# A change to a kernel

A Trainium2 kernel in Tile. Each change is traced through the code before it is run; then its result is given, and at the end why.

## The inputs

From the reference program:

~~~python
D_MODEL = 1024
BATCH = 1
SEQ = 1024
DEPTH = 1
N_META = 16
CHUNK = 128
PAD = CHUNK - N_META
HEAD_DIM = 64
SB_HEADS = 4
SB_W = SB_HEADS * HEAD_DIM
SSD_HEADS = 8
SSD_W = SSD_HEADS * HEAD_DIM
SSD_GROUPS = 2
SSD_STATE = 128
SSD_CONV = 4
SSD_CONV_DIM = SSD_W + 2 * SSD_GROUPS * SSD_STATE
HG_HEADS = 4
HG_DK = 64
HG_DV = 64
HG_W = HG_HEADS * HG_DV
D_MIX = SB_W + SSD_W + HG_W
D_FF = 4 * D_MODEL
EPS = 1e-6
TINY = 1e-30
IN_SIZES = (SB_W, SB_W, SB_W,
            SSD_W, SSD_W, SSD_GROUPS * SSD_STATE, SSD_GROUPS * SSD_STATE, SSD_HEADS,
            HG_HEADS * HG_DK, HG_HEADS * HG_DK, HG_W, HG_W)
D_IN = 3 * SB_W + 2 * SSD_W + 2 * SSD_GROUPS * SSD_STATE + SSD_HEADS + 2 * HG_HEADS * HG_DK + 2 * HG_W
kernel_name = 'hymba_sb_ssd_hgrn2_block'
_first_inputs = setup_inputs
_narrow_inputs = setup_inputs
~~~

The reference program's inputs, by name, type and shape:

~~~text
x: float32 [1, 1024, 1024]
meta_tokens: float32 [16, 1024]
hg_lb_logits: float32 [1, 256]
norm_mix_w: float32 [1, 1024]
w_in: float32 [1, 1024, 3336]
sb_q_norm: float32 [1, 64]
sb_k_norm: float32 [1, 64]
sb_out_norm: float32 [1, 4, 64]
ssd_conv_w: float32 [1, 4, 1024]
ssd_conv_b: float32 [1, 1024]
ssd_dt_bias: float32 [1, 8]
ssd_A_log: float32 [1, 8]
ssd_D: float32 [1, 8]
ssd_norm_w: float32 [1, 2, 256]
hg_out_norm: float32 [1, 4, 64]
w_out: float32 [1, 1024, 1024]
norm_mlp_w: float32 [1, 1024]
w_up: float32 [1, 1024, 4096]
w_down: float32 [1, 4096, 1024]
~~~

## The kernel

This version passes the check below. Parts that the changes do not touch are left out, as marked.

~~~python
from contextlib import ExitStack
import concourse.bass as bass
import concourse.tile as tile
from concourse import mybir
from concourse.masks import make_identity
from concourse._compat import with_exitstack
F32 = mybir.dt.float32
F32R = mybir.dt.float32r
BF16 = mybir.dt.bfloat16
U8 = mybir.dt.uint8
AF = mybir.ActivationFunctionType
ALU = mybir.AluOpType
P = 128
D = 1024
KC = D // P
SEQ = 1024
NT = SEQ // P
NM = 16
L = SEQ + NM
G3 = L + 16
# ... lines 21 to 26 stand in the diff
C_QK = 0
C_V = 512
C_Z = 768
C_X = 1280
C_DT = 2304
C_Q = 2312
C_F = 2568
C_I = 2824
NV = 264
PIECES = ((0, NM + 2 * P), (NM + 2 * P, 3 * P), (NM + 5 * P, 3 * P))
LEVELS = (1, 2, 4, 8, 16, 32, 64)
MIXK = (0, 1, 6, 7, 2, 3, 4, 5)
TILES = [(0, NM)] + [(NM + i * P, P) for i in range(NT)]
ITR = (7, 0)
PRE = (24, 16, 24, 14, 22, 28)
# ... lines 42 to 48 stand in the diff
def outer(ap, shape):
    return ap.rearrange("p (o n) -> p o n", o=1).broadcast_to(shape)
@with_exitstack
def tile_hybrid_block(
    ctx: ExitStack,
    tc: tile.TileContext,
    x, meta, norm_mix_w, w_in, sb_q_norm, sb_k_norm, sb_out_norm,
    conv_w, conv_b, dt_bias, a_log, ssd_d, ssd_norm_w, hg_out_norm,
# ... lines 57 to 68 stand in the diff
        return i
    def queue(i):
        if fixed[0] and last[0] is not None:
            behind(i, last[0])
        last[0] = i
        return i
    def mm(*a, **k):
        return queue(nc.tensor.matmul(*a, **k))
    def tr(*a, **k):
# ... lines 78 to 83 stand in the diff
        cnt[0] += 1
        return pool.tile([P] + list(shape), dt, tag=tag, bufs=BUFS[tag], name=f"{tag}_{cnt[0]}")
    def const(shape, name, dt=F32):
        return pool.tile([P] + list(shape), dt, tag=name, bufs=1, name=name)
    def ps(tag):
        cnt[0] += 1
        return psp.tile([P, 512], F32, tag=tag, bufs=PBUFS[tag], name=f"{tag}_{cnt[0]}")
    def dram(shape, name):
        return drp.tile(list(shape), F32, name=name)
    w_in, w_out, w_up, w_down = w_in[0], w_out[0], w_up[0], w_down[0]
    xf, outf = x[0], out[0]
    dr_x = dram([8, P, L], "dr_x")
    dr_qf = dram([2, P, L], "dr_qf")
    dr_f = dram([2, P, L], "dr_f")
    dr_k = dram([2, P, L], "dr_k")
    dr_z = dram([SEQ, 512], "dr_z")
# ... lines 100 to 105 stand in the diff
        if lastcp[0] is not None:
            behind(i, lastcp[0])
    def rms_r(ss, m, n):
        G.tensor_scalar(ss[:m, :n], ss[:m, :n], 1.0, EPS, ALU.mult, ALU.add)
        rms_last[0] = G.tensor_tensor(ss[:m, :n], ss[:m, :n], mhalf[:m, :n], op=ALU.pow)
    rms_last = [None]
    def rms_tile(tag="rr"):
        return sb([8], tag)
    def gemm_steps(dst, lhs, rhs, ks=range(KC)):
        ops = [(k, a, b) for k in ks for a, b in ((0, 0), (0, 1), (1, 0))]
        for j, (k, a, b) in enumerate(ops):
            mm(dst, lhsT=lhs(k, a), rhs=rhs(k, b), start=(j == 0), stop=(j == len(ops) - 1))
            yield
    def run(steps):
        for _ in steps:
            pass
    def take(steps, n):
        for _ in range(n):
            if next(steps, True):
                break
    def gemm(*args, **kw):
        for _ in gemm_steps(*args, **kw):
            pass
    xts, wvs = {}, []
    def load_x(i):
        xt = sb([G3], "g3")[:, 0:D]
        SY.dma_start(xt[:TILES[i][1]], meta if i == 0 else xf[(i - 1) * P:i * P, :])
        xts[i] = xt
    def stage_wv(q):
        st = sb([512], "st" if q < 3 else "a4").rearrange("p (k n) -> p k n", n=256)
        SY.dma_start(st, w_in[q * 256:(q + 1) * 256, C_V:C_V + 256].rearrange("(k p) n -> p k n", p=P))
        wvs.extend([st[:, 0, :], st[:, 1, :]])
    rows = sb([512], "a3")
# ... lines 139 to 144 left out
    wdt = sb([72], "sm")[:, 0:64].rearrange("p (k n) -> p k n", n=8)
# ... lines 146 to 157 left out
    ident = const([P], "ident")
# ... lines 159 to 161 left out
    nwt = const([3, KC], "nwt")
    pt = ps("pa")
    tr(pt[:, 0:8], rows[0:8, 0:P], ident[0:8, 0:8])
    V.tensor_copy(nwt[:, 0, :], pt[:, 0:8])
# ... lines 166 to 168 left out
    rowsel = sb([512], "igt")[:, 0:P]
    mi = const([2, P], "mi", F32R)
    identr, smask = mi[:, 0], mi[:, 1]
    wqk = const([64], "wqk")
    dbc = const([4, 8], "dbc")[:, 0:3]
    cwb = const([8, 5], "cwb")
    def more_constants():
# ... lines 176 to 182 stand in the diff
            SY.dma_start(dbc[:, j, :], src.broadcast_to([P, 8]))
        pt = ps("pa")
        tr(pt[:, 0:24], rows[0:24, 0:P], ident[0:24, 0:24])
        V.tensor_copy(nwt[:, 1:3, :], pt[:, 8:24].rearrange("p (a k) -> p a k", k=KC))
        pt = ps("pa")
        for f in range(8):
            tr(pt[:, 5 * f:5 * f + 5], crow[0:5, f * P:(f + 1) * P], ident[0:5, 0:5])
        V.tensor_copy(cwb, pt[:, 0:40].rearrange("p (a k) -> p a k", k=5))
        V.tensor_copy(identr, ident)
        V.tensor_copy(ident4.rearrange("p (h t) -> p h t", t=P), outer(ident, [P, 4, P]))
# ... lines 193 to 195 left out
        V.scalar_tensor_tensor(wqk, wqk, 0.125, wk_[:, 0:64], ALU.mult, ALU.mult)
    def masks():
        G.memset(rowsel, 0.0)
        G.affine_select(rowsel, rowsel, pattern=[[0, P]], base=-127, channel_multiplier=1,
                        compare_op=ALU.not_equal, fill=1.0)
        tmp = sb([512], "a1")
# ... lines 202 to 205 left out
        hm = sb([7, 64], "a2")
# ... lines 207 to 215 left out
    hT = [[sb([4, L], "g1", F32R) for _ in range(2)] for _ in range(2)]
    def hx(k, a, c0, n):
        return hT[k // 4][a][:, k % 4, c0:c0 + n]
    def load_cols(c0, w):
        w.extend(sb([KC, 512], "g2", F32R) for _ in range(2))
        for k in range(KC):
            st = sb([512], "st")
# ... lines 223 to 225 left out
    xns = {}
    def in_norm(i):
        m = TILES[i][1]
        xt = xts[i]
        xn = sb([K4], "k4")[:, 0:D]
        r = rms_tile()
        after(A.activation(xn[:m], xt[:m], AF.Square, scale=D ** -0.5, accum_out=r[:m, 0:1]))
        rms_r(r, m, 1)
        V.tensor_scalar(xn[:m], xt[:m], r[:m, 0:1], None, ALU.mult)
        xns[i] = xn
    def in_tr(i, q):
        col, m = TILES[i]
        pt = ps("pa")
        for j in range(4):
            k = 4 * q + j
            tr(pt[:, j * P:j * P + m], xns[i][:m, k * P:(k + 1) * P], ident[:m, :m])
        src = pt.rearrange("p (k t) -> p k t", t=P)[:, :, 0:m]
        hi, lo = hT[q][0][:, :, col:col + m], hT[q][1][:, :, col:col + m]
        urgent[0] = A.copy(hi, src)
        V.tensor_tensor(lo, src, hi, op=ALU.subtract)
# ... lines 246 to 252 stand in the diff
        G.memset(t, 0.0)
    wv = [sb([KC, NV], t, F32R) for t in ("wsA", "wsB")]
    vt = [None, None]
    order = [1, 2, 0, 3, 4, 5, 6, 7, 8]
    wq = []
    def in_gemm(n, i):
        m = TILES[i][1]
        pv = ps(("mq", "pc")[n % 2])
        yield from tok_steps(pv[:m, :NV], i, wv, 0, NV)
        if i:
            j = (i - 1) // 4
            if vt[j] is None:
                vt[j] = sb([G3], "g3")[:, 0:D].rearrange("p (a b) -> p a b", b=256)
            A.copy(vt[j][:, (i - 1) % 4, :], pv[:m, 0:256])
# ... lines 267 to 272 left out
    fixed[0] = True
# ... lines 274 to 305 left out
    def decays():
        V.tensor_tensor(dtt, dtt, b9(dbc[:, 0, :]), op=ALU.add)
        e = sb([9, 8], "sm")
        V.scalar_tensor_tensor(e, dtt, -1.0, dtt, ALU.mult, ALU.max)
        A.activation(e, e, AF.Exp, scale=-1.0)
        u1 = sb([9, 8], "sm")
        V.tensor_scalar(u1, e, 1.0, None, ALU.add)
        lg = sb([9, 8], "sm")
        A.activation(lg, u1, AF.Ln)
        er = sb([9, 8], "sm")
        V.scalar_tensor_tensor(er, u1, -1.0, e, ALU.add, ALU.subtract)
        V.reciprocal(u1, u1)
        V.tensor_tensor(er, er, u1, op=ALU.mult)
        V.tensor_tensor(lg, lg, er, op=ALU.subtract)
        V.scalar_tensor_tensor(dtt, dtt, 0.0, lg, ALU.max, ALU.add)
        an = sb([8], "rr")
        A.activation(an, dbc[:, 1, :], AF.Exp)
        gt = sb([9, 8], "sm")
        V.scalar_tensor_tensor(gt, dtt, -1.0, b9(an), ALU.mult, ALU.mult)
        A.activation(gt, gt, AF.Exp)
        gz = sb([G3], "g3")
        gs = sb([G3], "g3")
        G.memset(gs[0:8], 0.0)
        V.memset(gz[0:8, L:L + 1], 0.0)
        for g0 in range(0, 9, 3):
            yield
            pt = ps("pa")
# ... lines 333 to 338 left out
            else:
                col = TILES[g0][0]
# ... lines 341 to 345 left out
        cw = sb([K4], "k4")
# ... lines 347 to 354 left out
        pt = ps("pa")
        for i, (col, m) in enumerate(TILES):
# ... lines 357 to 361 left out
        pt = ps("pa")
# ... lines 363 to 366 left out
    def load_blk(c0):
        w = sb([KC * NV], "wsA" if nblk[0] % 2 == 0 else "wsB", F32R)
# ... lines 369 to 371 left out
        for q in range(2):
            st = sb([512], "st").rearrange("p (k n) -> p k n", n=P)
# ... lines 374 to 381 left out
    def conv_piece(f, w, j):
        c0, n = PIECES[j]
        pu = ps("mf")[:, :n]
        yield from feat_steps(pu, w, c0, n)
        u = sb([CU], "cu")
# ... lines 387 to 393 left out
        a = sb([3 * P], "ca")[:, 0:n]
# ... lines 395 to 402 left out
    def fq_piece(p, wf, wq_, j):
        c0, n = PIECES[j]
        pf = ps("mf")[:, :n]
        yield from feat_steps(pf, wf, c0, n)
        fg = sb([3 * P], "ca")[:, 0:n]
        kg = sb([CU], "cu")[:, 0:n]
        A.activation(fg, pf, AF.Sigmoid)
        A.activation(kg, pf, AF.Sigmoid, scale=-1.0)
# ... lines 411 to 413 left out
        pq = ps("mf")[:, :n]
        yield from feat_steps(pq, wq_, c0, n)
        q = sb([CU], "cu")[:, 0:n]
        A.activation(q, pq, AF.Sigmoid)
        V.tensor_tensor(q, pq, q, op=ALU.mult)
        G.tensor_mul(fg, fg, q)
# ... lines 420 to 424 left out
        lateral.append((nfill[0], p, kg, i0, o0, ni))
    def fq_dots():
        _, p, kg, i0, o0, ni = lateral.pop(0)
        pd = ps("pa")
        for i in range(ni):
# ... lines 430 to 436 stand in the diff
        V.reduce_sum(r[:m, :nh], nf[:m, :nh], axis=mybir.AxisListType.X)
        rms_r(r, m, nh)
        V.tensor_tensor(nf[:m, :nh], sv, inner(r[:m, :nh], [m, nh, 64]), op=ALU.mult)
        return nf
    def stack(src, m, tag, bank):
        hl = sb([4, 2, 64], tag, F32R)
        A.copy(hl[:m, :, 0, :], src)
        V.tensor_tensor(hl[:m, :, 1, :], src, hl[:m, :, 0, :], op=ALU.subtract)
        pt = ps(bank)
        hf = hl.bitcast(F32)
        for h in range(4):
            tr(pt[:, h * P:h * P + m], hf[:m, h].rearrange("p a d -> p (a d)"), ident[:m, :m])
        return pt
    kT = [sb([G3], "g3", F32R) for _ in range(4)]
# ... lines 451 to 454 left out
        pq = ps("mq" if i else "pc")
# ... lines 456 to 462 left out
    def prep_b(i):
        col, m = TILES[i]
        nf = nfs[i]
        pt = stack(nf[:m, 4:8] if i else nf[:m, 0:4], m, "a3", "pc")
# ... lines 467 to 470 left out
        pt = stack(nf[:, 0:4], m, "a2", "mq")
        qh = sb([512], "a4" if i % 2 else "qb", F32R)
        ql = sb([512], "a5" if i % 2 else "f4", F32R)
# ... lines 474 to 479 left out
    def scores(i, h):
# ... lines 481 to 486 left out
        kp = sb([G3 if tag == "g3" else K4], tag)
        sg = sb([G3 if tag == "g3" else K4], tag)
        for j in range(npc):
            c0, c1 = cuts[j], cuts[j + 1]
            pz = ps("pa")
            last = j == npc - 1
# ... lines 493 to 505 left out
    def values(i, h, po, ahead):
        sg = sgs.pop((i, h))
        for g0 in range(0, i, 4):
            grp = range(g0, min(i, g0 + 4))
            pw = ps("pb")
            for j in grp:
                tr(pw[:, (j - g0) * P:(j - g0 + 1) * P], sg[:, NM + j * P:NM + (j + 1) * P], ident)
            wT = sb([512], "wT")
# ... lines 514 to 522 left out
        for _ in ahead:
            fill(HGAP)
        if h == 3:
            pw = ps("pb")
            tr(pw[:, 0:P], wm[i % 2].rearrange("p h s -> p (h s)"), ident)
            wT = sb([512], "wT")
            urgent[0] = A.copy(wT[:, 0:P], pw[:, 0:P])
            fill(VGAP)
            mm(po[:, 0:256], lhsT=wT[:, 0:P], rhs=vmb, start=False, stop=True)
    def z_tile(i):
        pz = ps("mf")
        yield from tok_steps(pz, i, wz, 0, 512)
        zs = sb([512], "igt")
        A.activation(zs, pz, AF.Sigmoid)
        V.tensor_tensor(zs, pz, zs, op=ALU.mult)
        SY.dma_start(dr_z[(i - 1) * P:i * P, :], zs)
    im, wz = [None], []
    def ig_steps(i, w):
# ... lines 541 to 547 stand in the diff
        yield from gemm_steps(pz, lambda k, a: hx(k, a, col, P), lambda k, a: w[a][k])
        zs = sb([512], "st")
        A.copy(zs[:, 0:256], pz[:, 0:256])
        A.activation(zs[:, 256:512], pz[:, 256:512], AF.Sigmoid)
        V.tensor_tensor(zs[:, 256:512], pz[:, 256:512], zs[:, 256:512], op=ALU.mult)
        SY.dma_start(dr_ig[(i - 1) * P:i * P, :], zs)
# ... lines 554 to 556 left out
    def under(steps, loads, first=0, gap=8):
        for n, _ in enumerate(steps):
            if n >= first and (n - first) % gap == 0:
                next(loads, None)
            yield
# ... lines 562 to 583 left out
    def load_wi():
        for k in range(KC):
# ... lines 586 to 588 left out
                wk = [sb([G3], "g3", F32R)[:, 0:D].rearrange("p (k n) -> p k n", n=512) for _ in range(2)]
            for a in range(2):
                wi[a].append(wk[a][:, k % 2, :])
            st = sb([512], "st")
# ... lines 593 to 616 left out
    fixed[0] = True
# ... lines 618 to 653 left out
            po = ps("pc")
# ... lines 655 to 661 left out
    KORDER = (4, 5, 6, 7, 0, 1, 2, 3)
    def load_wo(q):
        if q == 0:
            w = [sb([KC, 512], "g2", F32R) for _ in range(2)]
        else:
            w = [sb([4 * L], "g1", F32R)[:, 0:4096].rearrange("p (k n) -> p k n", n=512) for _ in range(2)]
        wo.append(w)
        sts = []
        if q == 1:
            for k in KORDER[::2]:
                st = sb([G3], "g3")[:, 0:D].rearrange("p (k n) -> p k n", n=512)
# ... lines 673 to 677 left out
                sts.append(sb([512], "st"))
# ... lines 679 to 682 left out
    sst = const([512], "sst")
    hst = const([2, 2, 64], "mi")
    def ssd_x(xb, m):
        pt = ps("pb")
        for j in range(4):
            tr(pt[:m, j * P:(j + 1) * P], xb[:, j, :m], ident)
        xt = sb([8, 64], "a1")
        A.copy(xt[:m].rearrange("p h d -> p (h d)"), pt[:m])
        return xt
    def ssd_b(xb, m):
        pb = ps("mq")
        for j in range(2):
            tr(pb[:m, j * P:(j + 1) * P], xb[:, 4 + j, :m], ident)
        bt = sb([CU], "cu")
# ... lines 697 to 699 left out
        xd = sb([8, 64], "a2")
        G.tensor_tensor(xd[:m], xt[:m], inner(dtt[:m, c, :], [m, 8, 64]), op=ALU.mult)
        xw = sb([8, 64], "a3")
# ... lines 703 to 705 left out
        pst = ps("mq")
# ... lines 707 to 710 left out
    def hg_levels(qb, kx, f4, S, levels, m):
        for b in levels:
# ... lines 713 to 717 left out
            if qb is not None:
                qv = qb.rearrange("p q (n t b) -> p q n t b", t=2, b=b)
                sv = S.rearrange("p q (n t b) -> p q n t b", t=2, b=b)
                pl = ps("pa")
                for p in range(2):
                    mm(pl[:, p * P:(p + 1) * P], lhsT=kx[:, p, :], rhs=qv[:, 2 * p:2 * p + 2, :, 1, :],
                       start=True, stop=True)
                lq = V.tensor_tensor(qv[:, :, :, 1, :], qv[:, :, :, 1, :],
                                     fv[:, :, :, 0, 0:1].broadcast_to([P, 4, n, b]), op=ALU.mult)
# ... lines 727 to 729 left out
                behind(lastcp[0], lq)
            lastkv[0] = G.tensor_tensor(kv[:, :, :, 0, :], kv[:, :, :, 0, :],
                                        f2[:, :, :, 1, 0:1].broadcast_to([P, 2, n, b]), op=ALU.mult)
            if 2 * b < m or qb is not None:
                G.tensor_tensor(fv[:, :, :, 0, 0], fv[:, :, :, 0, 0], fv[:, :, :, 1, 0], op=ALU.mult)
    def hg_tokens(kx, m):
# ... lines 736 to 742 stand in the diff
        pk = ps("pc")
        for p in range(2):
            mm(pk[:, p * P:(p + 1) * P], lhsT=kt[:m, p * P:(p + 1) * P], rhs=iv[:m, p * P:(p + 1) * P],
               start=True, stop=True)
        return pk.rearrange("p (q h d) -> p q h d", q=4, d=64)
    def halves(fn):
        for h in range(2):
            fn(slice(64 * h, 64 * h + 64), h)
    def meta_states(steps):
        xb = sb([K4], "k4")[:, 0:8 * NM].rearrange("p (f t) -> p f t", t=NM)
        SY.dma_start(xb, dr_x[:, :, 0:NM].rearrange("f p t -> p f t"))
        kx = sb([CU], "cu")[:, 0:256].rearrange("p (q t) -> p q t", t=P)
        SY.dma_start(kx[:, :, 0:NM], dr_k[:, :, 0:NM].rearrange("f p t -> p f t"))
        f4 = sb([4, P], "f4")
        for h in range(2):
            SY.dma_start(f4[:, h::2, 0:NM], dr_f[:, :, 0:NM].rearrange("f p t -> p f t"))
        hg_levels(None, kx, f4, None, (1, 2, 4, 8), NM)
        xt, bt = ssd_x(xb, NM), ssd_b(xb, NM)
        _, xw = ssd_scaled(xt, 0, NM)
        take(steps, 12)
        kt = hg_tokens(kx, NM)
        take(steps, 12)
        pst = ssd_state(bt, xw, NM)
        A.copy(sst, pst)
        take(steps, 8)
        pk = hg_kv(kt, im[0], NM)
# ... lines 769 to 775 stand in the diff
        xn = [sb([K4 if t == "k4" else w], t)[:, 0:w] for t in tags]
        r, r2 = rms_tile(), rms_tile()
        for j, t in enumerate(xn):
            after(A.activation(t, hh[:, j * w:(j + 1) * w], AF.Square, scale=D ** -0.5, accum_out=r[:, j:j + 1]))
        if len(xn) > 1:
            G.tensor_tensor(r[:, 0:1], r[:, 0:1], r[:, 1:2], op=ALU.add)
# ... lines 782 to 798 stand in the diff
        t0 = (c - 1) * P
        cs = slice(NM + t0, NM + t0 + P)
        mix = sb([KC * NV], "wsA" if c % 2 else "wsB", F32R)
        mix = mix[:, 0:2 * KC * P].rearrange("p (a k n) -> p a k n", a=2, n=P)
        mixes[c] = mix
        if c <= 2:
            if c == 1:
                hgt[1] = sb([4, P], "qb"), sb([4, P], "f4"), sb([4, P], "a5")
            else:
                qf = sb([G3], "g3")[:, 0:D].rearrange("p (a q t) -> p a q t", a=2, t=P)
                hgt[0] = qf[:, 0], qf[:, 1], sb([4, P], "wT")
            halves(lambda s, h: G.memset(hgt[c % 2][0][s, 1 - h::2, :], 0.0))
            G.memset(hgt[c % 2][2], 0.0)
        qb, f4, S = hgt[c % 2]
        halves(lambda s, h: SY.dma_start(qb[s, h::2, :], dr_qf[:, s, cs].rearrange("f p t -> p f t")))
        kx = sb([CU], "cu")[:, 0:256].rearrange("p (q t) -> p q t", t=P)
        SY.dma_start(kx, dr_k[:, :, cs].rearrange("f p t -> p f t"))
        for h in range(2):
            SY.dma_start(f4[:, h::2, :], dr_f[:, :, cs].rearrange("f p t -> p f t"))
        xb = sb([K4], "k4")[:, 0:D].rearrange("p (f t) -> p f t", t=P)
        SY.dma_start(xb, dr_x[:, :, cs].rearrange("f p t -> p f t"))
        dec = sb([K4], "k4")[:, 0:D].rearrange("p (h t) -> p h t", t=P)
        SY.dma_start(dec, dr_g[:, cs].rearrange("(o h) t -> o h t", o=1).broadcast_to([P, 8, P]))
        ig = sb([512], "igt")
# ... lines 823 to 829 stand in the diff
        y = sb([8, 64], "wT")
        yf = y.rearrange("p h d -> p (h d)")
        ot = sb([3 * P], "ca")[:, 0:256].rearrange("p (h d) -> p h d", d=64)
        for n, b in enumerate(LEVELS):
            hg_levels(qb, kx, f4, S, (b,), P)
            if n <= 1:
                dg = dec[:, 4 * n:4 * n + 4, :].rearrange("p h t -> p (h t)")
                behind(V.tensor_tensor_scan(dg, dg, ident4, 0.0, ALU.mult, ALU.add), lastcp[0])
            if n == 0:
                xt = ssd_x(xb, P)
            elif n == 1:
                bt = ssd_b(xb, P)
            elif n == 2:
                pc = ps("pb")
                for g in range(2):
                    mm(pc[:, g * P:(g + 1) * P], lhsT=xb[:, 4 + g, :], rhs=xb[:, 6 + g, :], start=True, stop=True)
                py = ps("mq")
# ... lines 847 to 852 left out
            elif n in (3, 4):
# ... lines 854 to 856 left out
                if n == 3:
                    behind(G.tensor_tensor(xt, xt, inner(dbc[:, 2, :], [P, 8, 64]), op=ALU.mult), lastkv[0])
                    if nc_:
                        xn = mlp_pre(nc_, ("k4",))
                else:
                    behind(G.tensor_tensor(y, y, xt, op=ALU.add), lastkv[0])
            if n == 5:
                behind(G.tensor_tensor(xw, xd, inner(cwt[:, c, 1, :], [P, 8, 64]), op=ALU.mult), lastkv[0])
            elif n == 6:
                behind(G.tensor_tensor(ot, ig[:, 0:256].rearrange("p (h d) -> p h d", d=64),
                                       inner(dtok[:, c - 1].rearrange("p a b -> p (a b)"), [P, 4, 64]),
                                       op=ALU.mult), lastkv[0])
            if n >= 5 and nc_:
                take(steps, 2)
                mlp_tr(nc_, xn, (n - 5,))
                take(steps, per - 2)
# ... lines 873 to 879 stand in the diff
        take(steps, 1)
        V.tensor_tensor(yf, py, yf, op=ALU.add)
        V.tensor_tensor(yf, yf, zt, op=ALU.mult)
        rs = rms_tile()
        for g in range(2):
            A.activation(xd[:, 4 * g:4 * g + 4, :], y[:, 4 * g:4 * g + 4, :], AF.Square, scale=256 ** -0.5,
                         accum_out=rs[:, g:g + 1])
        kt = hg_tokens(kx, P)
        po = ps("pc")
        G.tensor_scalar(qb[64:P, 0::2, :], qb[64:P, 1::2, :], 1.0, 0.0, ALU.mult, ALU.add)
        for q in range(4):
            if q % 2 == 0:
                mm(po[:, q * 64:(q + 2) * 64], lhsT=qb[:, q, :], rhs=hst[:, q // 2], start=True, stop=False)
            mm(po[:, q * 64:(q + 1) * 64], lhsT=S[:, q, :], rhs=ig[:, q * 64:(q + 1) * 64], start=False, stop=q % 2 == 1)
# ... lines 894 to 897 left out
        ro = rms_tile("ro")
        sq = sb([3 * P], "ca")[:, 0:256]
        A.activation(sq, otf, AF.Square, scale=64 ** -0.5)
# ... lines 901 to 909 left out
        s3 = sst.rearrange("p (h d) -> p h d", d=64)
        V.tensor_tensor(s3, s3, inner(tot[:, c - 1, :], [P, 8, 64]), op=ALU.mult)
        V.tensor_tensor(sst, pst, sst, op=ALU.add)
# ... lines 913 to 916 left out
        p2 = ps("pc")
        for j in range(2):
            tr(p2[:, j * P:(j + 1) * P], ob[:, j * P:(j + 1) * P], ident)
        pt = ps("mq")
# ... lines 921 to 928 left out
        urgent[0] = A.copy(mix[:, 0, 0:4, :], p4)
        V.tensor_tensor(mix[:, 1, 0:4, :], p4, mix[:, 0, 0:4, :], op=ALU.subtract)
        take(steps, 1000)
    def out_steps(c):
        t0 = (c - 1) * P
        mix = mixes[c]
        hh = sb([G3], "g3")[:, 0:D]
        SY.dma_start(hh, xf[t0:t0 + P, :])
        h2.append(hh)
        for q in range(2):
            pp = ps("mf")
            yield from gemm_steps(pp, lambda k, a: mix[:, a, k, :], lambda k, a: wo[q][a][:, k, :],
                                  ks=KORDER)
            V.tensor_tensor(hh[:, q * 512:(q + 1) * 512], pp, hh[:, q * 512:(q + 1) * 512], op=ALU.add)
# ... lines 943 to 991 stand in the diff
    first = ig_all(range(0, 4))
    take(first, 30)
    meta_states(first)
    run(first)
# ... lines 996 to 1052 stand in the diff
def kernel(**inputs):
    import numpy as _np
    import concourse.bacc as _bacc
    from concourse.bass_utils import run_bass_kernel_spmd as _run
    nc = _bacc.Bacc("TRN2", target_bir_lowering=False, num_devices=1)
    arrays, args = {}, []
    for name in _INS:
        a = _np.ascontiguousarray(inputs[name])
        arrays[f"in_{name}_dram"] = a
        args.append(nc.dram_tensor(f"in_{name}_dram", a.shape, mybir.dt.from_np(a.dtype), kind="ExternalInput").ap())
    args.append(nc.dram_tensor("out_0_dram", (1, SEQ, D), F32, kind="ExternalOutput").ap())
    with tile.TileContext(nc, schedule_with_timeline_sim=True) as tc:
        tile_hybrid_block(tc, *args)
    r = _run(nc, [arrays], core_ids=[0])
    return r.results[0]["out_0_dram"]
~~~

## The check

Each version is built for the chip and then run in the instruction-level simulator with its race detector on. The run must end, and the outputs must be finite and agree with the reference within bounds. A version can fail by a data race, a semaphore race, a deadlock, NaN or inf, wrong values, a read of memory that it has not written, or a refusal by the build. The simulator fills memory that was never written with NaN and refuses most reads of bytes that still belong to an earlier tile. Tile gives a tile its slot at its first write; tiles of one tag take their slots in the order in which the code first writes them, while other ready work may be reordered; a deadlock over slots is found when the kernel is built.

## Change 1, to the kernel above

~~~diff
--- before.py
+++ after.py
@@ -21,6 +21,7 @@
 K4 = L + 48
 CU = 3 * P + 4
 NF = 32
+NQ = NF // 2
 EPS = 1e-6
 TINY = 1e-30
 NEG = -1e30
@@ -42,7 +43,7 @@
 FILL = (0, 20, 24, 28, 16, 40, 40, 46, 46)
 SGAP, HGAP, VGAP, LOADGAP, BGAP, QGAP, WGAP = 1, 6, 9, 20, 8, 3, 12
 BUFS = dict(g1=4, g2=2, g3=8, wsA=1, wsB=1, k4=4, st=3, a1=1, a2=1, a3=1, a4=1, a5=1, qb=1, f4=1, wT=2,
-            igt=1, kt=1, ob=1, cu=3, ca=2, rr=6, ro=2, sm=4)
+            igt=1, cu=3, ca=2, rr=6, ro=2, sm=4, sst=1)
 PBUFS = dict(mf=2, mq=1, pa=2, pb=1, pc=2)
 def inner(ap, shape):
     return ap.rearrange("p (n o) -> p n o", o=1).broadcast_to(shape)
@@ -57,12 +58,26 @@
     w_out, norm_mlp_w, w_up, w_down, out,
 ):
     nc = tc.nc
-    V, A, G, SY = nc.vector, nc.scalar, nc.gpsimd, nc.sync
+    pinned = [False]
     fixed, last, lastkv, lastcp, urgent = [False], [None], [None], [None], [None]
     def behind(i, j):
         tc.add_manual_dep(i.ins, j.ins.name,
                           mybir.DependencyInfo(mybir.DependencyClass.NoSync, mybir.DependencyReason.DATA),
                           reason="issue order")
+    class Pinned:
+        def __init__(self, eng):
+            self.eng, self.last = eng, None
+        def __getattr__(self, name):
+            fn = getattr(self.eng, name)
+            def issue(*a, **k):
+                i = fn(*a, **k)
+                if pinned[0]:
+                    if self.last is not None:
+                        behind(i, self.last)
+                    self.last = i
+                return i
+            return issue
+    V, A, G, SY = (Pinned(e) for e in (nc.vector, nc.scalar, nc.gpsimd, nc.sync))
     def after(i):
         if urgent[0] is not None:
             behind(i, urgent[0])
@@ -78,6 +93,7 @@
         return queue(nc.tensor.transpose(*a, **k))
     pool = ctx.enter_context(tc.tile_pool(name="sb", bufs=1))
     psp = ctx.enter_context(tc.tile_pool(name="psp", bufs=1, space=bass.MemoryType.PSUM))
+    kto = pool.tile([P, 512], F32, tag="kto", bufs=1, name="kto")
     drp = ctx.enter_context(tc.tile_pool(name="drp", bufs=1, space=bass.MemoryType.DRAM))
     cnt = [0]
     def sb(shape, tag, dt=F32):
@@ -100,6 +116,9 @@
     dr_ig = dram([SEQ, 512], "dr_ig")
     dr_o = dram([SEQ, 256], "dr_o")
     dr_g = dram([8, L], "dr_g")
+    dr_h = dram([SEQ, D], "dr_h")
+    dr_u = dram([NF, P, SEQ], "dr_u")
+    dr_m = dram([NQ, P, 512], "dr_m")
     def split_scaled(src, hi, lo, sc):
         after(A.activation(hi, src, AF.Identity, scale=sc))
         i = V.scalar_tensor_tensor(lo, src, sc, hi, ALU.mult, ALU.subtract)
@@ -176,7 +195,7 @@
         crow = sb([K4], "k4")
         SY.dma_start(crow[0:4, 0:D], conv_w[0])
         SY.dma_start(crow[4:5, 0:D], conv_b)
-        wk_ = sb([256], "ob")
+        wk_ = kto[:, 256:512]
         SY.dma_start(wqk, sb_q_norm.broadcast_to([P, 64]))
         SY.dma_start(wk_[:, 0:64], sb_k_norm.broadcast_to([P, 64]))
         for j, src in enumerate((dt_bias, a_log, ssd_d)):
@@ -246,7 +265,7 @@
     def tok_steps(dst, i, w, n0, n1):
         col, m = TILES[i]
         return gemm_steps(dst, lambda k, a: hx(k, a, col, m), lambda k, a: w[a][:, k, n0:n1])
-    vmb = sb([256], "kt")
+    vmb = kto[:, 0:256]
     V.memset(vmb, 0.0)
     wm = [const([4, 32], f"wm{j}") for j in range(2)]
     for t in wm:
@@ -430,7 +449,7 @@
             mm(pd[:, 2 * i:2 * i + 2], lhsT=kg[:, o0 + i * P:o0 + (i + 1) * P], rhs=blk1, start=True, stop=True)
         V.tensor_copy(dtok[:, i0:i0 + ni, p, :], pd[:, 0:2 * ni].rearrange("p (a b) -> p a b", b=2))
     def head_norm(src, m, nh, tag="a1"):
-        nf = sb([8 if tag == "a1" else 4, 64], tag)
+        nf = sb([8, 64], tag) if tag == "a1" else kto[:, 256:512].rearrange("p (h d) -> p h d", d=64)
         sv = src[:m, :nh * 64].rearrange("p (h d) -> p h d", d=64)
         r = rms_tile("rr" if tag == "a1" else "ro")
         A.activation(nf[:m, :nh], sv, AF.Square, scale=64 ** -0.5)
@@ -541,7 +560,7 @@
         pz = ps("mf")
         if i == 0:
             gemm(pz[:NM, :256], lambda k, a: hx(k, a, 0, NM), lambda k, a: w[a][k][:, 0:256])
-            im[0] = sb([256], "ob")
+            im[0] = kto[:, 256:512]
             A.copy(im[0][:NM], pz[:NM, :256])
             return
         col = TILES[i][0]
@@ -736,7 +755,7 @@
         pt = ps("pc")
         for p in range(2):
             tr(pt[:m, p * P:(p + 1) * P], kx[:, p, :m], ident)
-        kt = sb([256], "kt")
+        kt = kto[:, 0:256]
         A.copy(kt[:m], pt[:m, 0:256])
         return kt
     def hg_kv(kt, iv, m):
@@ -769,7 +788,7 @@
         G.memset(hst, 0.0)
         halves(lambda s, h: V.tensor_copy(hst[s, :, h, :], pk[s, 0:2, h, :]))
     h2, mixes, hgt = [], {}, {}
-    hn, ups = [None, None], []
+    hn = []
     def mlp_pre(c, tags):
         hh = h2[c - 1]
         w = D // len(tags)
@@ -782,17 +801,20 @@
         rms_r(r, P, 1)
         for j, t in enumerate(xn):
             A.activation(t, hh[:, j * w:(j + 1) * w], AF.Identity, scale=r[:, 0:1])
+        SY.dma_start(dr_h[(c - 1) * P:c * P, :], hh)
         return xn
+    def mlp_banks(xn, q, tag):
+        pt = ps(tag)
+        w = D // len(xn)
+        for j in range(4):
+            col = (4 * q + j) * P
+            tr(pt[:, j * P:(j + 1) * P], xn[col // w][:, col % w:col % w + P], ident)
+        return pt.rearrange("p (k t) -> p k t", t=P)
     def mlp_tr(c, xn, qq=(0, 1), tag="mf"):
-        half, off = (c - 1) // 4, ((c - 1) % 4) * P
-        w = D // len(xn)
+        off = (c - 1) * P
         for q in qq:
-            pt = ps(tag)
-            for j in range(4):
-                col = (4 * q + j) * P
-                tr(pt[:, j * P:(j + 1) * P], xn[col // w][:, col % w:col % w + P], ident)
-            src = pt.rearrange("p (k t) -> p k t", t=P)
-            hi, lo = (hn[half][a][:, 4 * q:4 * q + 4, off:off + P] for a in range(2))
+            src = mlp_banks(xn, q, tag)
+            hi, lo = (hn[a][:, 4 * q:4 * q + 4, off:off + P] for a in range(2))
             urgent[0] = A.copy(hi, src)
             V.tensor_tensor(lo, src, hi, op=ALU.subtract)
     def chunk(c, steps, per):
@@ -823,7 +845,7 @@
         SY.dma_start(ig, dr_ig[t0:t0 + P, :])
         zt = sb([512], "a4")
         SY.dma_start(zt, dr_z[t0:t0 + P, :])
-        ob = sb([256], "ob")
+        ob = kto[:, 256:512]
         SY.dma_start(ob, dr_o[t0:t0 + P, :])
         nc_ = c - 2 if 3 <= c <= 6 else None
         xd, xw = sb([8, 64], "a2"), sb([8, 64], "a3")
@@ -873,7 +895,7 @@
             else:
                 take(steps, per)
         if c == 8:
-            ups.append(first_up())
+            first_up()
         py = ps("pb")
         for h in range(8):
             mm(py[:, h * 64:(h + 1) * 64], lhsT=dec[:, h, :], rhs=xd[:, h, :], start=True, stop=True)
@@ -943,49 +965,248 @@
     def ig_all(tiles):
         for i in tiles:
             yield from ig_steps(i, wi)
-    def load_up(c):
-        if c == 0:
-            t = [sb([K4], "k4", F32R)[:, 0:D].rearrange("p (k n) -> p k n", n=256) for _ in range(4)]
-            w = [[t[2 * (k // 4) + a][:, k % 4, :] for k in range(KC)] for a in range(2)]
+    S = {}
+    def split(hi, lo, src, lo_on=V):
+        A.copy(hi, src)
+        lo_on.tensor_tensor(lo, src, hi, op=ALU.subtract)
+    def pair_sums(j, xn):
+        cs = slice(j * P, (j + 1) * P)
+        b21 = mlp_banks(xn, 0, "pa")
+        t0 = sb([G3], "g3")[:, 0:D].rearrange("p (a k t) -> p a k t", a=2, t=P)
+        t1 = sb([G3], "g3")[:, 0:D].rearrange("p (a k t) -> p a k t", a=2, t=P)
+        c21, s1, c11, c12 = t0[:, 0], t0[:, 1], t1[:, 0], t1[:, 1]
+        A.copy(c21, b21)
+        G.tensor_tensor(c11, hn[0][:, 0:4, cs], hn[1][:, 0:4, cs], op=ALU.add)
+        yield
+        b22 = mlp_banks(xn, 1, "pc")
+        V.tensor_tensor(s1, b22, c21, op=ALU.add)
+        G.tensor_tensor(c21, c11, c21, op=ALU.subtract)
+        yield
+        def both(i, src, lo_on=V):
+            hi, lo = (S[i][a][:, :, cs] for a in range(2))
+            split(hi, lo, src, lo_on)
+        both("22", b22)
+        G.tensor_tensor(c12, hn[0][:, 4:8, cs], hn[1][:, 4:8, cs], op=ALU.add)
+        yield
+        both("s1", s1)
+        G.tensor_tensor(c11, s1, c11, op=ALU.subtract)
+        yield
+        both("s3", c21)
+        G.tensor_tensor(c12, c12, c11, op=ALU.subtract)
+        yield
+        both("s2", c11)
+        yield
+        both("s4", c12, G)
+        yield
+    def product(pp, w, x, start=False):
+        ops = [(k, a, b) for k in range(4) for a, b in ((0, 0), (0, 1), (1, 0))]
+        for n, (k, a, b) in enumerate(ops):
+            mm(pp, lhsT=w[:, a, k, :], rhs=x[b][:, k, :], start=start and n == 0, stop=n == 11,
+               skip_group_check=not start)
+            yield
+    lraw, lw, banks = {}, {}, {}
+    def left_load(q):
+        if q < NQ:
+            lraw[q] = sb([G3], "g3")[:, 0:D].rearrange("p (k n) -> p k n", n=P)
+            SY.dma_start(lraw[q], w_up[:, 2 * q * P:(2 * q + 1) * P].rearrange("(k p) n -> p k n", p=P))
+    def left_split(q, h):
+        t = sb([K4], "k4", F32R)[:, 0:D].rearrange("p (a k n) -> p a k n", a=2, n=P)
+        for k in range(4):
+            split_scaled(lraw[q][:, 4 * h + k, :], t[:, 0, k, :], t[:, 1, k, :], nwt[:, 1, 4 * h + k:4 * h + k + 1])
+        lw[q, h] = t
+    def left_prep(q, h):
+        if h == 0:
+            left_load(q + 1)
+        left_split(q, h)
+    def left_mm(q, h):
+        if h == 0:
+            banks[q] = ps(("mf", "pb", "mf", "mq")[q % 4])
+        yield from product(banks[q], lw[q, h], [hn[a][:, 4 * h:4 * h + 4] for a in range(2)], start=h == 0)
+    def left_post(q, h):
+        if h == 0:
+            t = sb([512], ("a1", "a3")[q % 2])
+            A.copy(t, banks[q])
+            SY.dma_start(dr_m[q], t)
         else:
-            t = sb([4 * L], "g1", F32R)[:, 0:4096].rearrange("p (a k n) -> p a k n", a=2, n=256)
-            w = [[t[:, a, k, :] for k in range(KC)] for a in range(2)]
-        for q in range(4):
-            st = sb([512], "st").rearrange("p (k n) -> p k n", n=256)
-            SY.dma_start(st, w_up[q * 256:(q + 1) * 256, c * 256:(c + 1) * 256].rearrange("(k p) n -> p k n", p=P))
-            for j in range(2):
-                k = 2 * q + j
-                split_scaled(st[:, j, :], w[0][k], w[1][k], nwt[:, 1, k:k + 1])
-        return w
-    def load_down(c):
-        w = sb([4 * L], "g1", F32R)[:, 0:4096].rearrange("p (f a n) -> p f a n", f=2, n=D)
-        for j in range(2):
-            for q in range(2):
-                st = sb([512], "st")
-                qs_ = slice(q * 512, (q + 1) * 512)
-                SY.dma_start(st, w_down[(2 * c + j) * P:(2 * c + j + 1) * P, qs_])
-                G.tensor_scalar(w[:, j, 0, qs_], st, 1.0, 0.0, ALU.mult, ALU.add)
-                V.tensor_tensor(w[:, j, 1, qs_], st, w[:, j, 0, qs_], op=ALU.subtract)
-        return w
-    us = {}
-    def up_steps(c, w, j, halves_=(0, 1)):
-        if (c, j) not in us:
-            if c % 2 == 0:
-                u = sb([KC * NV], "wsA" if j == 0 else "wsB", F32R)[:, 0:2048]
-                u = u.rearrange("p (h a n) -> p h a n", h=2, a=2)
-                us[c, j] = [u[:, 0], u[:, 1]]
+            t = sb([512], ("a4", "sst")[q % 2])
+            A.activation(t, banks[q], AF.Relu)
+            G.tensor_mul(t, t, t)
+            SY.dma_start(dr_u[2 * q, :, 0:512], t)
+    raw, m1s, t1s, t2s, ra, Rb, Sb, rw, mid = {}, {}, {}, {}, {}, {}, {}, {}, {}
+    ncs, NCS = [0], 3 * NQ
+    def quad_load(q):
+        raw[q] = []
+        for h in range(2):
+            t = sb([G3], "g3")[:, 0:D].rearrange("p (k n) -> p k n", n=256)
+            SY.dma_start(t, w_up[h * 512:(h + 1) * 512, q * 256:(q + 1) * 256].rearrange("(k p) n -> p k n", p=P))
+            raw[q].append(t)
+    def quad_scale(q, h):
+        for k in range(4):
+            A.mul(raw[q][h][:, k, :], raw[q][h][:, k, :], nwt[:, 1, 4 * h + k:4 * h + k + 1])
+    def half(q, h, j):
+        return raw[q][h][:, :, j * P:(j + 1) * P]
+    def sum_tile(n):
+        return sb([512], ("wT", "wT", "a5")[n % 3]).rearrange("p (k n) -> p k n", n=P)
+    def sum_1(q):
+        t1s[q] = sum_tile(2 * q)
+        G.tensor_tensor(t1s[q], half(q, 0, 1), half(q, 0, 0), op=ALU.subtract)
+    def sum_2(q):
+        t2s[q] = sum_tile(2 * q + 1)
+        G.tensor_tensor(t2s[q], half(q, 1, 1), t1s[q], op=ALU.subtract)
+        G.tensor_tensor(half(q, 0, 1), half(q, 1, 1), half(q, 0, 1), op=ALU.subtract)
+    def sum_4(q):
+        G.tensor_tensor(half(q, 1, 0), half(q, 1, 0), t2s[q], op=ALU.subtract)
+    def m1_load(q):
+        m1s[q] = sb([512], ("a1", "a3")[q % 2])
+        SY.dma_start(m1s[q], dr_m[q])
+    def c_tile():
+        ncs[0] += 1
+        n = NCS - ncs[0]
+        return sb([512], ("a4", "st")[n % 2] if n < 6 else ("a4", "st", "igt")[n % 3])
+    def keep_u(f, half_, src):
+        V.scalar_tensor_tensor(src, src, 0.0, src, ALU.max, ALU.mult)
+        SY.dma_start(dr_u[f, :, half_ * 512:(half_ + 1) * 512], src)
+    def right_prep(o, q):
+        src = {"R6": lambda: t2s[q], "S5": lambda: t1s[q], "R7": lambda: half(q, 0, 1), "S3": lambda: half(q, 1, 1),
+               "R4": lambda: half(q, 1, 0)}[o]()
+        t = sb([K4], "k4", F32R)[:, 0:D].rearrange("p (a k n) -> p a k n", a=2, n=P)
+        split(t[:, 0], t[:, 1], src)
+        rw[o, q] = t
+        if o == "R6":
+            sum_4(q)
+    def right_mm(o, q):
+        if o == "R6":
+            Rb[q] = ps("pa")
+        elif o == "S5":
+            Sb[q] = ps("pc")
+        yield from product(Sb[q] if o[0] == "S" else Rb[q], rw[o, q],
+                           S[{"R6": "s2", "S5": "s1", "R7": "s3", "S3": "s4", "R4": "22"}[o]], start=o in ("R6", "S5"))
+    def right_post(o, q):
+        if o == "R6":
+            ra[q] = sb([512], "st")
+            V.tensor_tensor(ra[q], Rb[q], m1s[q], op=ALU.add)
+        elif o == "R7":
+            c = c_tile()
+            V.tensor_tensor(c, Rb[q], m1s[q], op=ALU.add)
+            V.tensor_tensor(c, Sb[q], c, op=ALU.add)
+            keep_u(2 * q + 1, 1, c)
+        elif o == "S3":
+            c = c_tile()
+            V.tensor_tensor(c, Sb[q], ra[q], op=ALU.add)
+            keep_u(2 * q + 1, 0, c)
+        elif o == "R4":
+            c = c_tile()
+            V.tensor_tensor(c, Rb[q], m1s[q], op=ALU.add)
+            keep_u(2 * q, 1, c)
+    STEPS = [[(1, [0]), (2, [0, 1])], [(3, [0, 1, 2])]]
+    STEPS += [[(s % 4, list(range(s, s + 4)))] for s in range(13)]
+    STEPS += [[(1, [13, 14, 15])], [(2, [14, 15]), (3, [15])]]
+    acc, Tu, Su, Tr, Sr, slabs = {}, {}, {}, {}, {}, []
+    def acc_load(t):
+        acc[t] = sb([G3], "g3")[:, 0:D]
+        SY.dma_start(acc[t], dr_h[t * P:(t + 1) * P, :])
+    def t_unit(o, k):
+        n = 7 * (k % 4) + o
+        if n not in Tu:
+            i, j = divmod(n, 4)
+            if i >= len(slabs):
+                if i == 5:
+                    slabs.append([sb([KC * NV], t, F32R)[:, 0:2048].rearrange("p (u b n) -> p u b n", b=2, n=512)
+                                  for t in ("wsA", "wsB")])
+                else:
+                    tag = ("g1", "g1", "g2", "g1", "g2", None, "g1")[i]
+                    slabs.append(sb([4 * L] if tag == "g1" else [4096], tag, F32R)[:, 0:4096].rearrange(
+                        "p (u b n) -> p u b n", b=2, n=512))
+            s = slabs[i]
+            Tu[n] = s[j // 2][:, j % 2] if isinstance(s, list) else s[:, j]
+        return Tu[n]
+    def s_unit(o):
+        if o not in Su:
+            if o < 4:
+                t = sb([K4], "k4", F32R)[:, 0:D].rearrange("p (a k n) -> p a k n", a=2, n=P)
+                Su[o] = [t[:, 0], t[:, 1]]
             else:
-                us[c, j] = [sb([K4], "k4", F32R)[:, 0:1024].rearrange("p (a n) -> p a n", a=2) for _ in range(2)]
-        for half in halves_:
-            u = us[c, j][half]
-            pu = ps("mf")
-            yield from gemm_steps(pu, lambda k, a: w[a][k][:, j * P:(j + 1) * P], lambda k, a: hn[half][a][:, k, :])
-            sq = sb([512], "a2" if half == 0 else "a4")
-            ru = sb([512], "a1" if half == 0 else "a3")
-            A.activation(ru, pu, AF.Relu)
-            V.tensor_mul(sq, ru, ru)
-            A.copy(u[:, 0, :], sq)
-            V.tensor_tensor(u[:, 1, :], sq, u[:, 0, :], op=ALU.subtract)
+                Su[o] = [sb([512], t, F32R).rearrange("p (k n) -> p k n", n=P)
+                         for t in (("st", "st"), ("a1", "a3"), ("a4", "st"))[o - 4]]
+        return Su[o]
+    def t_load(b, k):
+        if k >= NQ:
+            return
+        if b not in Tr:
+            Tr[b] = kto if b == "12" else sb([512], {"11": "sst", "22": "qb", "21": "f4"}[b])
+        i, j = int(b[0]) - 1, int(b[1]) - 1
+        SY.dma_start(Tr[b], w_down[(2 * k + i) * P:(2 * k + i + 1) * P, j * 512:(j + 1) * 512])
+    def s_load(b, s):
+        if s >= len(STEPS):
+            return
+        if b not in Sr:
+            Sr[b] = sb([512], {"11": "wT", "12": "wT", "21": "a5", "22": "igt"}[b]).rearrange("p (k n) -> p k n", n=P)
+        i, j = int(b[0]) - 1, int(b[1]) - 1
+        n = 0
+        for t, ks in STEPS[s]:
+            src = dr_u[2 * ks[0] + j:2 * ks[-1] + j + 1:2, :, (t + 4 * i) * P:(t + 4 * i + 1) * P]
+            SY.dma_start(Sr[b][:, n:n + len(ks), :], src.rearrange("f p t -> p f t"))
+            n += len(ks)
+    TB = ("11", "11", "11", "22", "12", "21", "22")
+    SB_ = ("11", "21", "11", "21", "11", "12", "22")
+    def t_aux(j):
+        k, o = divmod(j, 7)
+        if k >= NQ:
+            return
+        u = t_unit(o, k)
+        split(u[:, 0], u[:, 1], Tr[TB[o]], G if k < 2 or o >= 4 else V)
+        x, y, z, w = (Tr[b] for b in ("11", "12", "22", "21"))
+        if o == 0:
+            G.tensor_tensor(x, y, x, op=ALU.subtract)
+        elif o == 1:
+            G.tensor_tensor(x, z, x, op=ALU.subtract)
+        elif o == 2:
+            G.tensor_tensor(y, z, y, op=ALU.subtract)
+        elif o == 3:
+            G.tensor_tensor(z, w, x, op=ALU.subtract)
+            t_load("11", k + 1)
+        else:
+            t_load(TB[o], k + 1)
+    def s_aux(s, o):
+        if s >= len(STEPS):
+            return
+        n = sum(len(ks) for _, ks in STEPS[s])
+        a, b, c, d = (Sr[i][:, 0:n] for i in ("11", "12", "21", "22"))
+        u = s_unit(o)
+        split(u[0][:, 0:n], u[1][:, 0:n], Sr[SB_[o]][:, 0:n])
+        if o == 0:
+            G.tensor_tensor(c, c, d, op=ALU.add)
+        elif o == 1:
+            G.tensor_tensor(a, c, a, op=ALU.subtract)
+        elif o == 2:
+            G.tensor_tensor(c, b, a, op=ALU.subtract)
+        elif o == 3:
+            G.tensor_tensor(a, d, a, op=ALU.subtract)
+        if o >= 3:
+            s_load(SB_[o], s + 1)
+    down_banks = {}
+    CHAIN = (("pa", 0, 0), ("pc", 1, 1), ("pa", 0, 1), ("pc", 0, 1), ("pa", 1, 1), ("mf", 0, 0), ("pa", 1, 0))
+    def down_mm(s, o):
+        n = 0
+        for t, ks in STEPS[s]:
+            tag = CHAIN[o][0]
+            start = o in (0, 1, 5)
+            if start:
+                down_banks[s, t, tag] = ps(tag)
+            pd = down_banks[s, t, tag]
+            ops = [(i, a, b) for i in range(len(ks)) for a, b in ((0, 0), (0, 1), (1, 0))]
+            for m, (i, a, b) in enumerate(ops):
+                mm(pd, lhsT=Su[o][a][:, n + i, :], rhs=t_unit(o, ks[i])[:, b, :], start=start and m == 0,
+                   stop=m == len(ops) - 1, skip_group_check=not start)
+                yield
+            n += len(ks)
+    def down_post(s, o):
+        tag, i, j = CHAIN[o]
+        for t, ks in STEPS[s]:
+            r, cs = t + 4 * i, slice(j * 512, (j + 1) * 512)
+            V.tensor_tensor(acc[r][:, cs], down_banks[s, t, tag], acc[r][:, cs], op=ALU.add)
+            if ks[-1] == NQ - 1 and o >= 3:
+                SY.dma_start(outf[r * P:(r + 1) * P, cs], acc[r][:, cs])
     fill(1000)
     for g in side:
         run(g)
@@ -996,57 +1217,104 @@
     wo0 = load_wo(0)
     chunk(1, under(ig_all(range(4, 9)), wo0, 0, WGAP), 15)
     run(wo0)
-    hn[0] = [sb([4 * L], "g1", F32R)[:, 0:4096].rearrange("p (k n) -> p k n", n=512) for _ in range(2)]
+    hn.extend(sb([4 * L], "g1", F32R)[:, 0:4096].rearrange("p (k n) -> p k n", n=512) for _ in range(2))
     wo1 = load_wo(1)
     for c in range(2, 8):
         chunk(c, under(out_steps(c - 1), wo1, 0, 5), 5)
     def first_up():
-        w = load_up(0)
         xns[5] = mlp_pre(5, ("qb", "f4"))
         xns[6] = mlp_pre(6, ("a5", "igt"))
-        return w
+        left_load(0)
+        left_load(1)
+        left_split(0, 0)
+        left_split(0, 1)
     def tail_steps():
         yield from out_steps(7)
-        yield from up_steps(0, ups[0], 0, (0,))
+        yield from left_mm(0, 0)
+        left_post(0, 0)
+        yield from left_mm(0, 1)
+        left_post(0, 1)
     chunk(8, tail_steps(), 5)
-    hn[1] = [sb([KC, 512], "g2", F32R) for _ in range(2)]
+    pinned[0] = True
+    xns[7] = mlp_pre(7, ("wT", "wT"))
+    ps0 = pair_sums(0, xns[5])
     t8 = out_steps(8)
-    take(t8, 30)
-    for c in (5, 6):
-        for q in range(2):
-            mlp_tr(c, xns[c], (q,), "pa")
-            take(t8, 4)
-    xns[7] = mlp_pre(7, ("wT", "wT"))
+    left_load(2)
+    take(t8, 24)
+    left_split(1, 0)
+    next(ps0)
     run(t8)
-    xns[8] = mlp_pre(8, ("qb", "f4"))
-    u1 = up_steps(0, ups[0], 1, (0,))
-    take(u1, 14)
-    mlp_tr(7, xns[7], (0,), "pa")
-    take(u1, 4)
-    mlp_tr(7, xns[7], (1,), "pa")
-    run(u1)
-    mlp_tr(8, xns[8], tag="pa")
-    fixed[0] = False
-    def down(c, wd, t):
-        half, off = t // 4, (t % 4) * P
-        for q in range(2):
-            qs_ = slice(q * 512, (q + 1) * 512)
-            pd = ps("pa" if q == 0 else "pc")
-            gemm(pd, lambda k, a: us[c, k][half][:, a, off:off + P], lambda k, a: wd[:, k, a, qs_], ks=range(2))
-            V.tensor_tensor(h2[t][:, qs_], pd, h2[t][:, qs_], op=ALU.add)
-            if c == NF // 2 - 1 and (q == 1 or t == NT - 1):
-                s0 = q * 512 if t == NT - 1 else 0
-                SY.dma_start(outf[t * P:(t + 1) * P, s0:(q + 1) * 512], h2[t][:, s0:(q + 1) * 512])
-    wu, wd = ups[0], load_down(0)
-    for c in range(NF // 2):
-        if c:
-            wu, wd = load_up(c), load_down(c)
+    next(ps0)
+    slab = lambda tag: sb([4 * L] if tag == "g1" else [4096], tag, F32R)[:, 0:4096].rearrange(
+        "p (a k n) -> p a k n", a=2, n=512)
+    for i, tag in (("s2", "g2"), ("s3", "g2"), ("22", "g1"), ("s1", "g1")):
+        t = slab(tag)
+        S[i] = [t[:, 0], t[:, 1]]
+    S["s4"] = [sb([KC * NV], t, F32R)[:, 0:2048].rearrange("p (k n) -> p k n", n=512) for t in ("wsA", "wsB")]
+    def background():
+        yield
+        xns[8] = mlp_pre(8, ("qb", "f4"))
+        yield
+        yield from ps0
+        for j in range(1, 4):
+            yield from pair_sums(j, xns[5 + j])
+    order_ = [("L", 0, 1)]
+    for q in range(2, NQ):
+        order_ += [("L", 0, q), ("L", 1, q - 1)]
+    order_ += [("L", 1, NQ - 1), ("R6", 0)]
+    for q in range(NQ - 2):
+        order_ += [("S5", q), ("R7", q), ("R6", q + 1), ("S3", q), ("R4", q)]
+    e, z = NQ - 2, NQ - 1
+    order_ += [("S5", e), ("R6", z), ("R7", e), ("S5", z), ("R7", z), ("S3", e), ("S3", z), ("R4", e), ("R4", z)]
+    D0 = len(order_)
+    order_ += [("D", s, o) for s in range(len(STEPS)) for o in range(7)]
+    at = {}
+    def when(i, fn, *args):
+        at.setdefault(max(0, i), []).append((fn, args))
+    for q in range(NQ):
+        i6 = order_.index(("R6", q))
+        when(i6 - 8, quad_load, q)
+        when(i6 - 5, quad_scale, q, 0)
+        when(i6 - 4, quad_scale, q, 1)
+        when(i6 - 4, sum_1, q)
+        when(i6 - 3, sum_2, q)
+        when(i6 - (1 if q == z else 2), m1_load, q)
+    for b in ("11", "12", "22", "21"):
+        when(D0 - 16, t_load, b, 0)
+    for b in ("21", "22", "11", "12"):
+        when(D0 - 8, s_load, b, 0)
+    for i, t in ((-10, 1), (-9, 5), (-8, 2), (-7, 6), (0, 3), (1, 7), (3, 0), (4, 4)):
+        when(D0 + i, acc_load, t)
+    for j in range(7 * NQ):
+        when(D0 + j - 12 - (j % 7 == 6), t_aux, j)
+    for s in range(len(STEPS)):
+        for o in range(7):
+            when(D0 + 7 * s + min(o, 5) - 3, s_aux, s, o)
+    def prep(i):
+        if i < D0:
+            it = order_[i]
+            if it[0] == "L":
+                if i:
+                    left_prep(it[2], it[1])
+            else:
+                right_prep(*it)
+    bg = background()
+    prep(1)
+    for i, it in enumerate(order_):
+        if i + 2 < len(order_):
+            prep(i + 2)
+        for fn, args in at.get(i, ()):
+            fn(*args)
+        if it[0] == "L":
+            run(left_mm(it[2], it[1]))
+            left_post(it[2], it[1])
+            next(bg, None)
+        elif it[0] == "D":
+            run(down_mm(it[1], it[2]))
+            down_post(it[1], it[2])
         else:
-            down(0, wd, 0)
-        for j in range(2):
-            run(up_steps(c, wu, j, (0, 1) if c else (1,)))
-        for t in range(0 if c else 1, NT):
-            down(c, wd, t)
+            run(right_mm(*it))
+            right_post(*it)
 _INS = ["x", "meta_tokens", "norm_mix_w", "w_in", "sb_q_norm", "sb_k_norm", "sb_out_norm",
         "ssd_conv_w", "ssd_conv_b", "ssd_dt_bias", "ssd_A_log", "ssd_D", "ssd_norm_w", "hg_out_norm",
         "w_out", "norm_mlp_w", "w_up", "w_down"]
~~~

### Trace

1. The diff, in order.
   - `NQ` = 16 is added. `BUFS` drops `kt`/`ob` and adds `sst=1`.
   - `Pinned` wraps V, A, G and SY. It chains each engine's instructions once `pinned[0]` is set.
   - One `kto` tile [P,512] replaces the `kt` and `ob` tiles, in `wk_`, `vmb`, `im`, `head_norm`, `hg_tokens` and `chunk`.
   - DRAM tiles `dr_h`, `dr_u`, `dr_m` are added, and `mlp_pre` stores `hh`.
   - `mlp_tr` is split into `mlp_banks`. `hn` becomes one pair, for tokens 0..511.
   - `load_up`, `load_down`, `up_steps` and `down` give way to a seven-product (Winograd) scheme for both MLP gemms, over tags g1, g2, g3, k4, ws*, st, a*, wT, igt, qb, f4, sst and banks mf, pb, mq, pa, pc.
   - The driver becomes `order_` with a table `at`.

2. `kto`. Does a later alias overwrite live data? Columns 0:256 hold `vmb`, then `kt`. Columns 256:512 hold `wk_`, then `nf`, then `im[0]`, then `ob`. The old tags had one slot each, and in the code these lifetimes are disjoint in code order: each is last read before the next is written. Accesses to one tile are ordered by tracked dependencies. `im[0]` is written by `take(first, 30)`, after `run(g)` over the sides, and `ob` is loaded in chunk 1 after `meta_states`. `Tr["12"] = kto` is first loaded at item 94, long after chunk 8. Space: 2048 bytes replace 1024 + 1024, so there is no growth. Closed.

3. Chunk 8. `first_up` makes `mlp_pre(6, ("a5", "igt"))` while `ig` is still to be read. Can this lock? `pinned[0]` is still False there, so those activations can wait while others issue. The removed version made the same allocation at the same point, and the store of `hh` needs no igt slot. k4 holds xb, dec and two left weights, 4 of 4. The new left steps start after the 48 steps of `out_steps(7)`. The levels take 35, then `first_up` runs, so `lw[0, 0]` exists before `left_mm`. `left_post(0,0)` takes a1 after `xt` died at n == 4. `left_post(0,1)` takes a4 after `zt` is read. Closed.

4. Algebra of up. A is x (token half, d half), B is w_up.
   - `pair_sums`: c21 = A21, s1 = A22+A21, then c21 = A11−A21 = S3. c11 = s1−A11 = S2, and c12 = A12−S2 = S4.
   - Weights: t1 = B12−B11, t2 = B22−t1, half(0,1) = B22−B12, half(1,0) = B21−t2.
   - R6 gives P6, and ra = P6+P1. R7 adds P7; with P5 and P1 that is C22, stored as (2q+1, half 1).
   - S3 makes P5+P3, plus ra, which is C12, stored as (2q+1, 0). R4 gives C21, stored as (2q, 1).
   - The left pass stores P1 in `dr_m`, then relu² of P1+P2 in (2q, 0).
   All four quarters are written and correct.

5. Algebra of down. Units on T: B11, T1, T2, B22, T3, B21, B21−T2. Units on S: A11, S1, S2, S4, S3, A12, A22. `a = d - a` gives A22−S2 = A11−A21. The pa bank holds P1, U2, U3, U3−P4. pc holds P5, then P5+P3. mf holds P2. The additions give C11 = P1+P2, C12 = U2+P5+P3, C22 = P5+U3, C21 = U3−P4. Stores at o ≥ 3 come after each quarter's last addition. STEPS gives t=1 the k 0, 1–4, 5–8, 9–12, 13–15. t=2 gets 0–1, 2–5, …, 14–15; t=3 gets 0–2, …, 11–14, 15; t=0 gets four fours. Each k is covered once.

6. PSUM. Does a read between groups spoil accumulation? Later products use `start=False` on the same bank. By the Trainium skill's PSUM page, VectorE/ScalarE accesses do not alter the written bits, so these add. The start matmul covers all 512 columns, and each open group has its own bank. pa holds R(q) and R(q+1). At the end Rb 14 and 15 fill pa, and Sb 14 and 15 fill pc. Step 0 of down has two t, hence 2 pa, 2 pc, 2 mf. Left banks rotate mf, pb, mf, mq with two open. Closed.

7. Indices. L items are 0..29 and R6(0) = 30. R6(q) = 28+5q for q ≥ 1; R6(14) = 98, R6(15) = 102, D0 = 110. Background needs 2 + 5 + 21 = 28 yields and 30 `next` calls come, so all S are written before item 30.

8. g3, 8 slots, all engines pinned. Can a load wait for a later release?
   - Item 25: lraw 14, 15, two pair tiles, raw 0 and 1 (4 tiles): 8.
   - Item 30: raw 0, 1, 2: 6.
   - Items 100..103: raw 13 was last read by `prep(100)` at item 98; raw 14, 15 are 4, plus four acc: 8.
   - Items 110..114 load four more acc after raw 14 and 15 are finished at 106 and 107: 8.
   It fits exactly, and no load needs a later release.

9. k4, 4 slots. At 107 the right weights 107, 108, 109 and Su[0] make 4. Su[1..3] at 108..110 each follow the matmuls that free one. Closed.

10. Small tags.
   - Sum tiles: t1s[14] is n=28 (wT), t2s[14] a5, t1s[15] wT, and t2s[15] wT at 99, after S5(14) was prepared in that item.
   - `s_load` at 102 takes wT, wT, a5 and igt, after `right_prep` of S5(15) in the same item. igt is no longer used by `c_tile`, since its last six calls use a4/st.
   - m1s: same-parity q+2 loads at R6+8, after R4(q) at R6+7. q=15 loads at 101, after R4(13) at 100.
   - Su[4] takes two st at 111, Su[5] and Su[6] take a1, a3, a4, st at 112, all after item 109.
   Closed.

11. T units. Unit (o,k) is written at D0+7k+o−12 and first read for k ≥ 4 at D0+7(k−1)+o, five items later. It is overwritten by k+4 at D0+7k+16+o, after its last read at D0+7k+14+o. For o=6 the write comes one item sooner, still one after. Slabs: g1 at 98 and 102 take the hn tiles, g2 at 106 follows S5/R7 uses of s2 and s3, g1 at 110 takes s1, ws at 117 takes s4, g1 at 122 takes "22". Every earlier reader is already issued.

12. S units: `s_aux(s, o)` at D0+7s+min(o,5)−3 lies after step s−1's use and before its own. `Sr["22"]` reloads at D0+7s+2 and is next read at D0+7s+4. `dr_u` reads for step 0 need only q 0 and 1; later ones come after the up phase. DRAM tiles are tracked.

13. Operands. G touches only SBUF, such as hn, c tiles, raw, Sr, Tr. V reads at most one PSUM tensor per instruction, as in `V.tensor_tensor(s1, b22, c21, ...)`. `S` in `chunk` is a local name. `Pinned` needs every call to return an instruction; the A.copy and tensor_tensor returns are used so elsewhere. `A.mul` with a [P,1] operand is new and its return is not shown. Whether hidden lines define another `split` or `half` is not shown either.

14. Weighing. No fault was found. The riskiest new accesses are the acc loads with exactly 8 g3 slots under pinned order, closed by `right_prep` for R4(13) at item 98, and T unit 6, overwritten one item after its last read. Numerical growth from seven-product sums is mild with hi/lo splitting. The forecast is a pass.

Verdict before the run: it passes the check (chance of passing: 83 in 100).

### Result

The version passed the check. It also gave the right result on a Trainium2 chip.

## Why change 1 passed

A near version deadlocked:

~~~text
DeadlockException: Deadlock detected!
Tile wT_1343_8882 (needed by I-8883, InstTensorTensor from kernel.py::73) is waiting for a slot of tag 'wT' of pool 'sb' (bufs=2); all of that tag's slots are held by wT_1328_8783, wT_1340_8860.
Tile a3_1348_8908 (needed by I-8909, InstDMACopy from kernel.py::73) is waiting for a slot of tag 'a3' of pool 'sb' (bufs=1); all of that tag's slots are held by a3_1318_8715.
If the tiles on a line above must be live at the same time, raise bufs= for their tag or give some of them another tag.
  line 1331, in kernel: with tile.TileContext(nc, schedule_with_timeline_sim=True) as tc:
~~~

From that version to this one (the hunks that bear on the fault; 3 others are left out):

~~~diff
--- before.py
+++ after.py
@@ -1265,5 +1266,5 @@
         order_ += [("S5", q), ("R7", q), ("R6", q + 1), ("S3", q), ("R4", q)]
     e, z = NQ - 2, NQ - 1
-    order_ += [("R6", z), ("S5", e), ("S5", z), ("R7", e), ("R7", z), ("S3", e), ("S3", z), ("R4", e), ("R4", z)]
+    order_ += [("S5", e), ("R6", z), ("R7", e), ("S5", z), ("R7", z), ("S3", e), ("S3", z), ("R4", e), ("R4", z)]
     D0 = len(order_)
     order_ += [("D", s, o) for s in range(len(STEPS)) for o in range(7)]
@@ -1278,5 +1279,5 @@
         when(i6 - 4, sum_1, q)
         when(i6 - 3, sum_2, q)
-        when(i6 - 2, m1_load, q)
+        when(i6 - (1 if q == z else 2), m1_load, q)
     for b in ("11", "12", "22", "21"):
         when(D0 - 16, t_load, b, 0)
~~~

Slot lifetimes under pinned issue order are most at risk in tag `wT`, `bufs=2`. `sum_tile` gives wT to `t1s[14]` (n=28), `t1s[15]` (n=30) and `t2s[15]` (n=31), so `t2s[15]` needs the slot of `t1s[14]`, whose last reader is the split in `right_prep("S5", 14)`.

In the near version R6(15) is item 101 and S5(14) item 102. `sum_2(15)` runs at 98. `prep(101)`, at item 99, issues the `A.copy` and V subtract that read `t2s[15]`. `prep(102)`, at item 100, issues the split that reads `t1s[14]`. `Pinned` keeps the second split behind the first on A and V, so they and the sum wait on each other. This fits the message: an `InstTensorTensor` waits for wT, held by two tiles (likely `t1s[14]` and `t1s[15]`). The `a3` line is likely `m1s[15]` waiting for `m1s[13]`, last read in R4(13)'s post at item 100, behind the stuck V split: a consequence, though the message does not say so.

Now S5(14) is 101 and R6(15) is 102. `prep(101)` precedes `sum_2(15)` within item 99, and `m1_load(15)` at 101 follows R4(13). The deciding rule, from code and message: under pinned order, a slot's last reader must not be issued behind a reader of the tile that needs the slot.

The trace in hindsight. Step 10 decided it: `t2s[15]` takes wT at item 99 "after S5(14) was prepared in that item", which is exactly the place the near version breaks. Two details are false. Step 11, "S5/R7 uses of s2 and s3": `s2` is read by R6, last at item 102; `s1` belongs to S5. The slab at 106 still comes later. Step 10, "q+2 loads at R6+8, after R4(q) at R6+7": for q=0 these are items 36 and 35, that is R6+6 and R6+5; the order holds. The pass settles step 13's doubts about the return of `A.mul` and hidden redefinitions, and the exact g3 fit of step 8 at build.

To carry over. When engines are pinned to code order and a work list is reordered, check for each small tag that the last reader of the tile giving up the slot is issued before any reader of the tile that takes it.
